# A change to a kernel

A Trainium2 kernel in raw Bass. Each change is traced through the code before it is run; then its result is given, and at the end why.

## The inputs

From the reference program:

~~~python
D_MODEL = 2048
BATCH = 1
SEQ = 256
DEPTH = 1
DEC_BATCH = 8
DEC_SEQ = 1
PAST_LEN = 2048
PAGE_SIZE = 128
N_HEADS = 8
HEAD_DIM = 64
V_DIM = 2 * HEAD_DIM
ATTN_QK_WIDTH = N_HEADS * 2 * HEAD_DIM
ATTN_V_WIDTH = N_HEADS * V_DIM
SSM_WIDTH = D_MODEL // 2
SSM_GROUP = 16
N_GROUPS = SSM_WIDTH // SSM_GROUP
STATE_DIM = 64
D_FF = 5504
CONV_W = 3
NUM_BUCKETS = 32
MAX_EXACT = NUM_BUCKETS // 2
MAX_DISTANCE = 128
Q_BLOCK = 128
LN_EPS = 1e-5
NEG_INF = -1e30
Q_END = ATTN_QK_WIDTH
K_END = 2 * ATTN_QK_WIDTH
V_END = K_END + ATTN_V_WIDTH
U_END = V_END + SSM_WIDTH
GA_END = U_END + D_MODEL
IN_WIDTH = GA_END + D_MODEL
kernel_name = 'diffattn_s5_gated_convffn_deepnorm_step'
~~~

The reference program's inputs, by name, type and shape:

~~~text
x_prompt: float32 [1, 256, 2048]
x_sample: float32 [8, 1, 2048]
cache_k: float32 [1, 160, 128, 8, 2, 64]
cache_v: float32 [1, 160, 128, 8, 128]
state_ssm_re: float32 [1, 8, 64, 64]
state_ssm_im: float32 [1, 8, 64, 64]
state_conv: float32 [1, 8, 2, 11008]
page_table: int32 [8, 16]
rel_bias: float32 [32, 8]
w_in: float32 [1, 2048, 8192]
lambda_q1: float32 [1, 64]
lambda_k1: float32 [1, 64]
lambda_q2: float32 [1, 64]
lambda_k2: float32 [1, 64]
subln_g: float32 [1, 128]
ssm_a_re: float32 [1, 64, 64]
ssm_a_im: float32 [1, 64, 64]
ssm_log_dt: float32 [1, 64]
ssm_b_re: float32 [1, 64, 64, 16]
ssm_b_im: float32 [1, 64, 64, 16]
ssm_c_re: float32 [1, 64, 16, 64]
ssm_c_im: float32 [1, 64, 16, 64]
ssm_d: float32 [1, 1024]
w_glu: float32 [1, 1024, 1024]
w_proj_attn: float32 [1, 1024, 2048]
w_proj_ssm: float32 [1, 1024, 2048]
w_out: float32 [1, 2048, 2048]
ln1_g: float32 [1, 2048]
ln1_b: float32 [1, 2048]
w_up: float32 [1, 2048, 11008]
conv_w: float32 [1, 3, 11008]
conv_b: float32 [1, 11008]
w_down: float32 [1, 5504, 2048]
ln2_g: float32 [1, 2048]
ln2_b: float32 [1, 2048]
~~~

## The kernel

This version passes the check below. Parts that the changes do not touch are left out, as marked.

~~~python
from contextlib import ExitStack
import numpy as np
import concourse.bass as bass
from concourse import mybir
ALU = mybir.AluOpType
ACT = mybir.ActivationFunctionType
AX = mybir.AxisListType
F32 = mybir.dt.float32
I32 = mybir.dt.int32
F32R = mybir.dt.float32r
P = 128
D = 2048
T = 256
B = 8
N = T + B
H = 8
HD = 64
PAGES = 16
POOL_PAGES = 160
KW = H * 2 * HD
SW = 1024
G = 64
S = 64
C = 16
PAIRS = G // 2
FF = 5504
FT = FF // P
KT = D // P
HT = SW // P
NB = 32
SLOTS = 4
# ... lines 32 to 40 left out
OH_TOEP, OH_PAGE, OH_NEW = 0, 384, 384 + PAGES * P
# ... lines 42 to 60 left out
def wait(eng, sem, value):
    if isinstance(value, int) and value <= 0:
        return
    eng.wait_ge(sem, value)
class Chain:
# ... lines 66 to 71 left out
    def wait(self, n=None):
        wait(self.eng, self.sem, self.base + (self.n if n is None else n))
# ... lines 74 to 76 left out
    def leave(self, turns):
        assert self.n == self.per, (self.n, self.per)
        self.base, self.n = self.outer + turns * self.per, 0
def build(nc, a, out, scratch):
    with ExitStack() as ctx:
        def sb(name, cols, dt=F32, rows=P):
# ... lines 83 to 85 left out
        w_in, w_glu, w_pa, w_ps, w_out, w_up, w_down = (
# ... lines 87 to 101 left out
        GATES = 2 * KT * N
# ... lines 103 to 110 left out
        gd = sb("gates", 11264)
        big = sb("big", FT * N)
        mm = sb("matrices", KT * N)
        att = sb("att", H * N)
# ... lines 115 to 117 left out
        par_rows = sb("parameter_rows", 4 * P)
# ... lines 119 to 121 left out
        q_s = sb("q_sample", H * B)
# ... lines 123 to 125 left out
        ln_rows = xf[:, 0:4 * P]
        score, prob = mm[:, KW:KW + 272], mm[:, KW + 272:KW + 544]
        multiples_i = q_s[:, 0:32].bitcast(I32)
        bank = [ctx.enter_context(nc.psum_tensor(f"bank{i}", [P, 512], F32)) for i in range(8)]
        def slot(j, kt):
            return ring[:, (j * KT + kt) * P:(j * KT + kt + 1) * P]
# ... lines 132 to 137 left out
        def xtile(k):
            return xt[:, k * N:(k + 1) * N]
        x3 = xt[:, :].rearrange("p (k n) -> p k n", n=N)
        x_rows = big[:, 0:3 * D].rearrange("p (c d) -> p c d", c=3)
        k_ring = [big[:, i * KW:(i + 1) * KW] for i in range(4)]
# ... lines 143 to 147 left out
        gate = gd[:, 0:GATES]
# ... lines 149 to 159 left out
        u_all = gcut(HT * N)
        q_t, k_t, v_t, u_t = gcut(N), gcut(N), gcut(N), gcut(N)
        s_sb, p_sb = gcut(768), gcut(768)
        p_diff, p_diff_t = gcut(384), gcut(384)
        v_rows, k_rows = gcut(256), gcut(256)
# ... lines 165 to 171 left out
        mst = bcut(512)
        ang = bcut(2048)
        MT = mm[:, 0:HT * 512].rearrange("p (t c) -> p t c", t=HT)
# ... lines 175 to 181 left out
        def sems(*names):
            return [sem(n) for n in names]
        wh_ready, wh_used, wl_ready, hn_ready = sems("weights_hi_ready", "weights_hi_used", "weights_lo_ready",
                                                     "h_unsplit_ready")
        ring_in = sems(*(f"weights_in{j}" for j in range(SLOTS)))
        k_in = sems(*(f"k_in{j}" for j in range(4)))
        v_in = sems(*(f"v_in{j}" for j in range(4)))
        xs_in, tab_in, par_in, st_in = sems("x_in", "table_in", "params_in", "state_in")
        rows_in, b_in, c_in, x0_in, page_in = sems("scan_rows_in", "b_in", "c_in", "x0_in", "pages_in")
        toep_out, toep_in = sems("toeplitz_out", "toeplitz_in")
        kv_stored, out_stored, upr_stored, y_stored = sems("kv_stored", "out_stored", "up_rows_stored", "y_stored")
        x_zero, rel_ready, const_ready, mt_zero = sems("x_rows_zeroed", "rel_ready", "constants_ready", "matrices_zeroed")
        bpad_zero, mult_ready = sems("b_padding_zeroed", "angle_multiples")
        tr, tr_used = sems("setup_transposed", "setup_copied")
        s5_tr, s5_used, s5_act, s5_dve = sems("s5_transposed", "s5_copied", "s5_act_steps", "s5_dve_steps")
        kv_zero, lam_exp = sems("kv_new_zeroed", "lambda_exp")
        pool_c, dve_c, act_c = sems("pool_chain", "dve_chain", "act_chain")
        slot_done, z_read, zv_read = sems("m_tiles_done", "m_tiles_read_by_act", "m_tiles_read_by_dve")
        kt_done, kt_read, vt_done, vt_read = sems("k_transposed", "k_rows_copied", "v_transposed", "v_rows_copied")
# ... lines 201 to 208 stand in the diff
            "diag_q_ready", "q_broadcast", "q_broadcast_copied", "kq_ready", "kq_reduced")
        smax_ready, gmax_ready, ssub_ready, sexp_ready, lsum_ready, lsum_done, spv_done, v_used, o_read = sems(
            "page_max_ready", "global_max_ready", "shifted_ready", "sample_exp_ready", "page_sum_ready",
            "denominator_ready", "sample_pv_done", "v_pages_used", "sample_out_read")
        w_ready, o_copied, ocomb_done = sems("map_weights_ready", "sample_pv_copied", "sample_out_done")
        gelu_act, gelu_dve = sems("gelu_act", "gelu_dve")
        sq_ready, ms_done, root_ready, att_ready, glu_t, ssm_ready, merged_ready, r_ready = sems(
            "squares_ready", "mean_squares", "roots_ready", "att_ready", "glu_tanh", "ssm_ready", "merged_ready",
            "residual_ready")
        mean_done, cent_ready, csq_ready, var_done, std_ready, norm_ready, h_ready = sems(
            "mean_done", "centred", "centred_squares", "var_done", "std_ready", "normalised", "h_ready")
        tap0, tap_done, th_ready, th_used, hid_ready = sems("tap0", "taps_done", "tanh_ready", "tanh_used", "hidden_ready")
        upt_done, upt_read, yt_done, yt_read = sems(
            "up_rows_transposed", "up_rows_copied", "y_transposed", "y_copied")
        block = ctx.enter_context(nc.Block())
        L1, L2 = 4 * H, 8 * H
        GLU, PROJ, OUT = L2 + HT, L2 + HT + KT, L2 + HT + 2 * KT
        UP = OUT + 2 * FT
        SPLIT_UP, SPLIT_DOWN = OUT - GLU, UP - GLU
        @block.sync
        def _(sp):
            def load_slot(n, j, *parts, split=False):
                if split:
                    sp.wait_ge(wl_ready, n - SLOTS - GLU + 1)
                else:
                    wait(sp, slot_done, n - SLOTS + 1)
                k0 = 0
                for w, rows, col in parts:
                    src = w[0:rows, bass.ds(col, P)].rearrange("(k p) m -> p k m", p=P)
                    sp.dma_start(slot3(j, k0, k0 + rows // P), src).then_inc(ring_in[j], 16)
                    k0 += rows // P
# ... lines 240 to 251 left out
            for n, name in enumerate(("ssm_c_re", "ssm_c_im")):
                rows = c_rows[:, n * 1024:(n + 1) * 1024].rearrange("p (t e s) -> p t e s", t=HT, e=2)
# ... lines 254 to 279 left out
            sp.dma_start(mm[0:NB + 1, 0:OH_COLS], a["buckets"]).then_inc(tab_in, 16)
            sp.wait_ge(rel_ready, 1)
            sp.dma_start(small[0:NB, 32:32 + H], a["rel_bias"]).then_inc(tab_in, 16)
            sp.dma_start(page_no[0:1, :], a["page_table"].rearrange("(o b) g -> o (b g)", o=1)).then_inc(page_in, 16)
            sp.dma_start(out["conv_sample"][0, :, 0, :], a["state_conv"][0, :, 1, :]).then_inc(out_stored, 16)
            load_slot(2, 2, (w_in, D, 2 * SW))
            load_slot(3, 3, (w_in, D, 3 * SW))
            sp.wait_ge(tr_used, 22)
            sp.dma_start(scratch, toep_rows[0:H, :].unsqueeze(1).to_broadcast([H, P, 384])).then_inc(toep_out, 16)
            sp.wait_ge(toep_out, 16)
            b3 = bias.rearrange("p (h x) -> p h x", h=H)
            sp.dma_start(b3[:, :, 0:256],
                         bass.AP(scratch.tensor, P - 1, [[383, P], [384 * P, H], [1, 256]])).then_inc(toep_in, 16)
# ... lines 293 to 317 stand in the diff
                    if values:
# ... lines 319 to 326 stand in the diff
            for r, name in enumerate(("ssm_re_sample", "ssm_im_sample")):
                for h in range(2):
                    sp.dma_start(out[name][h * P:(h + 1) * P, :],
# ... lines 330 to 332 left out
            load_batch(1, True, True)
            with sp.Fori(2, B) as b:
                load_batch(b, True, True)
            load_batch(B, False, True)
            with sp.Fori(0, HT // 4) as i:
                for j in range(4):
                    load_slot(L2 + 4 * i + j, j, (w_glu, SW, i * 4 * P + j * P))
            def load_proj(i, split=True):
                for j in range(4):
                    load_slot(GLU + 4 * i + j, j, (w_pa, SW, i * 4 * P + j * P), (w_ps, SW, i * 4 * P + j * P),
                              split=split)
            load_proj(0, False)
            with sp.Fori(1, KT // 4) as i:
# ... lines 346 to 353 left out
            def store_up(n, pairs):
                sp.wait_ge(upt_read, n + 1)
                for v in range(2):
                    rows = up_rows.rearrange("r (q v m) -> r v q m", q=2, v=2)[:, v, 0:pairs, :]
                    cols = bass.ds(v * FF + n * 2 * P, pairs * P)
# ... lines 359 to 381 left out
            for c in range(3):
                sp.wait_ge(yt_read, 4 * c + 4)
                rows = big[:, c * D:(c + 1) * D]
# ... lines 385 to 393 left out
        def _(pool):
# ... lines 395 to 407 left out
            pool.tensor_copy(small[:, 320:352], multiples_i[:, 0:32]).then_inc(mult_ready, 1)
            pool.memset(kv_new[:, :], 0.0).then_inc(bpad_zero, 1)
            pool.wait_ge(tr, 24)
            pool.memset(MT[:, :, 256:512], 0.0).then_inc(mt_zero, 1)
# ... lines 412 to 415 left out
            pool.wait_ge(s5_used, 10)
            ang4 = ang.rearrange("p (r q e) -> p r q e", r=2, q=PAIRS)
            def rotation(t, p):
                n = 4 * t + p
                def fine(r):
                    return ang4[:, r, bass.ds(n, 1), 0:16].to_broadcast([P, 16, 16])
                def coarse(r):
                    return ang4[:, r, bass.ds(n, 1), 16:32].rearrange("p o e -> p e o").to_broadcast([P, 16, 16])
                cos, sin = (tab[p % 2][:, r * 256:(r + 1) * 256].rearrange("p (a b) -> p a b", a=16) for r in range(2))
                t1, t2, t3, t4 = (ptmp[:, k * 256:(k + 1) * 256].rearrange("p (a b) -> p a b", a=16) for k in range(4))
                wait(pool, tab_ready, n)
                ch.did(pool.tensor_tensor(t1, coarse(0), fine(0), ALU.mult))
                ch.did(pool.tensor_tensor(t2, coarse(1), fine(1), ALU.mult))
                ch.did(pool.tensor_tensor(t3, coarse(1), fine(0), ALU.mult))
                ch.did(pool.tensor_tensor(t4, coarse(0), fine(1), ALU.mult))
                wait(pool, xs_ready, n - 1)
                ch.wait()
# ... lines 433 to 441 stand in the diff
                ch.enter(t, 1, 20)
                s5_tile(t)
            ch.leave(HT - 1)
            pool.wait_ge(c_done, 4 * HT)
            pool.wait_ge(xf_read, 4 * HT)
            def score_products(b):
                for p in range(PAGES + 1):
                    if p < PAGES:
                        pool.wait_ge(k_in[p % 4], 16 * (4 * b + p // 4 + 1))
# ... lines 451 to 453 left out
                    keys = k_ring[p % 4] if p < PAGES else k_new
                    pool.tensor_tensor(kq[p % 2], keys, q_all, ALU.mult).then_inc(kq_ready, 1)
                pool.wait_ge(smax_ready, b + 1)
                pool.partition_all_reduce(small[:, 528:544], small[:, 512:528], P,
                                          bass.bass_isa.ReduceOp.max).then_inc(gmax_ready, 1)
            for b in range(B):
                score_products(b)
            def low(m, off, k_tiles):
                pool.wait_ge(wh_ready, m + 1)
                pool.wait_ge(slot_done, GLU + m - 1)
                cols = slice((off % 2) * KT * P, (off % 2) * KT * P + k_tiles * P)
                pool.tensor_tensor(w_lo[:, cols].bitcast(F32R), slot3(off % SLOTS, 0, k_tiles).rearrange("p k m -> p (k m)"),
                                   w_hi[:, cols], ALU.subtract).then_inc(wl_ready, 1)
            with pool.Fori(0, SPLIT_DOWN // 4) as i:
# ... lines 468 to 471 left out
            with pool.Fori(0, KT // 4) as i:
# ... lines 473 to 476 left out
        def _(pe):
            def transpose(dst, src):
                k = src.shape[0]
                return pe.transpose(dst, src, ident[0:k, 0:k])
            pe.wait_ge(const_ready, 7)
            pe.wait_ge(xs_in, 32)
            for k in range(KT):
                wait(pe, tr_used, k - 3)
# ... lines 485 to 520 stand in the diff
            last.then_inc(s5_tr, 1)
            pe.wait_ge(c_in, 64)
            for k in range(4):
                wait(pe, s5_used, k - 2)
                for t in range(2):
                    for r in range(2):
                        at = r * 1024 + (2 * k + t) * P
# ... lines 528 to 533 stand in the diff
                last = transpose(bank[5][:, k * PAIRS:(k + 1) * PAIRS], yg[0:PAIRS, (9 + k) * P:(10 + k) * P])
            last.then_inc(s5_tr, 1)
            pe.wait_ge(s5_dve, 4)
            for k in range(4):
                pe.wait_ge(s5_used, 3 + k)
                for t in range(2):
                    for r in range(2):
                        at = r * 1024 + (2 * k + t) * P
# ... lines 542 to 561 stand in the diff
                pe.matmul(bank[6][:, 0:N], mst[rows, 0:P], u_t[rows, :], start=True, stop=True)
                pe.matmul(bank[7][:, 0:N], mst[rows, P:2 * P], u_t[rows, :], start=True, stop=True).then_inc(b_done, 1)
# ... lines 564 to 569 stand in the diff
                                     x_st[p % 2][:, r * N:(r + 1) * N], start=(r == 0), stop=(r == 1))
                last.then_inc(c_done, 1)
            def scores(i):
                pe.wait_ge(z_read, 4 * i + 2)
                wait(pe, pv_read, i)
                wait(pe, max_ready, i)
                for j in range(2):
                    rows = slice(64 * j, 64 * j + 64)
                    pe.matmul(bank[4 + j][:, 0:256], q_t[rows, P:2 * P], k_t[rows, 0:T], start=True, stop=True)
                    last = pe.matmul(bank[4 + j][:, 256:384], q_t[rows, 0:P], k_t[rows, 0:P], start=True, stop=True)
                last.then_inc(sc_done, 1)
            def to_rows(src, done, free, count):
                wait(pe, free, count)
# ... lines 583 to 628 stand in the diff
            for r in range(2):
                last = transpose(bank[2][0:PAIRS, r * P:(r + 1) * P], xf4[:, r, 0, :])
            last.then_inc(xft, 1)
# ... lines 632 to 638 left out
            pe.wait_ge(y_ready, HT)
            pe.wait_ge(pv_read, H)
# ... lines 641 to 645 left out
            def gate_part(b, r, c):
                if c == 0:
                    pe.wait_ge(z_read, L1 + 4 * b + r - 1)
                    pe.wait_ge(ring_in[r], 16 * (H + b + 1))
                for k in range(4 * c, 4 * c + 4):
                    last = pe.matmul(bank[r % 2][:, 0:N], slot(r, k), xtile(k), start=(k == 0), stop=(k == KT - 1))
                if c == 3:
                    last.then_inc(slot_done, 1)
# ... lines 654 to 657 left out
            def page_pv(b, p):
# ... lines 659 to 663 left out
                values = v_ring[p % 4] if p < PAGES else v_new
                for g in range(2):
                    last = pe.matmul(bank[4 + g][0:16, :], prob[:, p * 16:(p + 1) * 16], values[:, g * 512:(g + 1) * 512],
                                     start=(p == 0), stop=(p == PAGES))
                last.then_inc(v_used if p < PAGES else spv_done, 1)
# ... lines 669 to 676 left out
            def decode(b, scored, summed, more=True):
                if summed:
                    denominators(b - 1)
                for r in range(4):
# ... lines 681 to 687 stand in the diff
                if summed:
                    page_pv(b - 1, PAGES)
                    combine(b - 1)
# ... lines 691 to 693 left out
            with pe.Fori(2, B - 1) as b:
# ... lines 695 to 704 left out
            y_tiles = [yg[:, k * N:(k + 1) * N] for k in range(HT)]
            pe.wait_ge(gelu_dve, 2)
            with pe.Fori(0, 2) as i:
                for j in range(4):
                    pe.wait_ge(z_read, L2 + 4 * i + j - 1)
# ... lines 710 to 791 left out
            for c in range(3):
                for g in range(4):
                    n = 4 * c + g
                    wait(pe, yt_read, n - 3)
                    for k in range(4):
                        if c == 0:
                            pe.wait_ge(h_ready, KT + 4 * g + k + 1)
                        tile = xtile(4 * g + k)[:, c * P:min(N, (c + 1) * P)]
# ... lines 800 to 802 left out
        def _(act):
            def copy(dst, src, scale=1.0):
                return act.activation(dst, src, ACT.Copy, scale=scale)
# ... lines 806 to 812 left out
            act.wait_ge(s5_dve, 2)
            act.activation(row(6), row(10), ACT.Sin, scale=TWO_PI_DOWN).then_inc(s5_act, 1)
            act.activation(row(7), row(5), ACT.Sin, scale=-TWO_PI_DOWN, bias=small[0:PAIRS, 4:5]).then_inc(s5_act, 1)
# ... lines 816 to 827 stand in the diff
            act.wait_ge(s5_dve, 7)
            for r, src in enumerate((att[:, 1024:2048], att[:, 0:1024])):
                if r == 0:
                    act.activation(ang[:, 0:1024], src, ACT.Sin, scale=-TWO_PI_DOWN, bias=small[:, 4:5]).then_inc(s5_act, 1)
                else:
# ... lines 833 to 839 stand in the diff
                     x_st[p % 2].rearrange("p (r n) -> p r n", r=2)[:, :, T - 1:N]).then_inc(xf_read, 1)
            def exps(i):
                act.wait_ge(max_ready, i + 1)
                wait(act, pd_ready, i)
                for blk, cols in enumerate((slice(0, 256), slice(256, 384))):
                    for j in range(2):
                        k = 2 * blk + j
                        src = s_sb[:, 384 * j + cols.start:384 * j + cols.stop]
                        dst = p_sb[:, 384 * j + cols.start:384 * j + cols.stop]
# ... lines 849 to 896 stand in the diff
            copy(x0_rows[:, :], bank[5][:, :]).then_inc(xft_read, 1)
            gelu_t = mm[:, H * N:2 * H * N]
            act.wait_ge(y_ready, HT)
            act.wait_ge(mst_ready, HT)
            act.activation(gelu_t, yg[:, :], ACT.Square).then_inc(gelu_act, 1)
            act.wait_ge(gelu_dve, 1)
            act.activation(gelu_t, gelu_t, ACT.Tanh, scale=0.7978845608028654).then_inc(gelu_act, 1)
            def query(b):
                act.wait_ge(qb_done, b + 1)
                wait(act, kq_ready, 17 * b)
                copy(q_all[:, 0:512], bank[2][:, :], HD ** -0.5)
                copy(q_all[:, 512:1024], bank[3][:, :], HD ** -0.5).then_inc(qb_ready, 1)
            def copy_sums(b):
                act.wait_ge(spv_done, b + 1)
                wait(act, ocomb_done, b)
                copy(o_rows[:, 0:512], bank[4][0:16, :])
                copy(o_rows[:, 512:1024], bank[5][0:16, :]).then_inc(o_copied, 1)
# ... lines 914 to 920 stand in the diff
                    act.activation(gate[:, bass.ds((4 * b + r) * N, N)], bank[r % 2][:, 0:N], ACT.Tanh,
                                   scale=0.5).then_inc(z_read, 1)
                if summed:
# ... lines 924 to 926 left out
            query(0)
            decode(0, False)
            with act.Fori(1, B - 1) as b:
# ... lines 930 to 934 left out
            act.activation(sq, att[:, :], ACT.Square).then_inc(sq_ready, 1)
# ... lines 936 to 939 left out
            def high(g, off, branch=False, k_tiles=KT):
                g, j = g + off // SLOTS, off % SLOTS
                base = 16 * (2 * H + 2)
                act.wait_ge(ring_in[j], (g + 1) * 32 + base if branch else (g + 1) * 16 + base + 16 * 4)
                wait(act, wh_used, 4 * g + j - 1)
                wait(act, wl_ready, 4 * g + j - 1)
                act.activation(w_hi[:, (j % 2) * KT * P:(j % 2) * KT * P + k_tiles * P].bitcast(F32R),
                               slot3(j, 0, k_tiles).rearrange("p k m -> p (k m)"), ACT.Copy).then_inc(wh_ready, 1)
            for j in range(HT):
                act.wait_ge(slot_done, L2 + j + 1)
                wait(act, ssm_ready, j - 1)
                act.activation(big[:, 4352 + (j % 2) * N:4352 + (j % 2 + 1) * N], bank[j % 2][:, 0:N], ACT.Tanh,
                               scale=0.25).then_inc(z_read, 1)
                if j >= HT - 2:
                    high(0, j - HT + 2, True)
            def norm(ln):
# ... lines 956 to 961 left out
                for k in range(KT):
# ... lines 963 to 965 left out
                    act.activation(xtile(k) if ln else h_tmp[k % 4], xtile(k), ACT.Identity,
                                   scale=ln_par[:, 32 * ln + k:32 * ln + k + 1],
# ... lines 968 to 1006 left out
            first = SPLIT_DOWN // 4
# ... lines 1008 to 1017 left out
        def _(dve):
# ... lines 1019 to 1063 left out
            for k in range(4):
                dve.wait_ge(s5_tr, 2 + k)
                src = bank[4 + (1 + k) % 4][:, :].rearrange("p (t r q g c) -> p t r q g c", t=2, r=2, q=4, g=2)
                dst = MT[:, 2 * k:2 * k + 2, 256:512].rearrange("p t (r q g c) -> p t r q g c", r=2, q=4, g=2)
                for t in range(2):
                    for g in range(2):
                        rows = slice(64 * g, 64 * g + 64)
# ... lines 1071 to 1081 left out
            for r, ((x, y), op) in enumerate((((fr, fi), ALU.subtract), ((fi, fr), ALU.add))):
                ch.did(dve.tensor_tensor(w0, b_re, x, ALU.mult))
                link(dve.tensor_tensor(w1, b_im, y, ALU.mult))
                for g in range(2):
                    rows = slice(64 * g, 64 * g + 64)
                    dst = kv_new[rows, r * 1024:(r + 1) * 1024].rearrange("p (q c) -> p q c", c=2 * C)[:, :, g * C:(g + 1) * C]
# ... lines 1088 to 1119 left out
            def states(t, p):
                n = 4 * t + p
                q = bass.ds(n, 1)
                def par(k):
                    return scan_par[:, bass.ds(k * PAIRS + n, 1)]
                def old(r):
                    return x04[:, r, :, q].rearrange("p b o -> p (b o)")
                cos, sin = tab[p % 2][:, 0:256], tab[p % 2][:, 256:512]
                re, im = bank[6], bank[7]
                x_re, x_im = x_st[p % 2][:, 0:N], x_st[p % 2][:, N:2 * N]
                s_re, s_im = small[:, 400:408], small[:, 408:416]
                dve.wait_ge(tab_ready, n + 1)
                dve.wait_ge(b_done, n + 1)
                wait(dve, xs_ready, n)
                ch.did(dve.tensor_tensor(rot[0], re[:, 0:T], cos, ALU.mult))
                n1 = ch.did(dve.tensor_tensor(rot[1], im[:, 0:T], sin, ALU.mult))
                ch.did(dve.tensor_tensor(rot[2], im[:, 0:T], cos, ALU.mult))
                n2 = ch.did(dve.tensor_tensor(rot[3], re[:, 0:T], sin, ALU.mult))
                ch.did(dve.scalar_tensor_tensor(s_re, old(0), par(2), re[:, T:N], ALU.mult, ALU.add))
                dve.scalar_tensor_tensor(s_im, old(1), par(2), im[:, T:N], ALU.mult, ALU.add).then_inc(b_read, 1)
                ch.wait(n1)
                n1 = ch.did(dve.tensor_tensor(z_re, rot[0], rot[1], ALU.add))
                ch.wait(n2)
                n2 = ch.did(dve.tensor_tensor(z_im, rot[2], rot[3], ALU.subtract))
                decay = par(0).to_broadcast([P, T])
                ch.wait(n1)
                n1 = ch.did(dve.tensor_tensor_scan(y_re, decay, z_re, 0.0, ALU.mult, ALU.add))
                ch.wait(n2)
                n2 = ch.did(dve.tensor_tensor_scan(y_im, decay, z_im, 0.0, ALU.mult, ALU.add))
                wait(dve, c_done, n - 1)
                wait(dve, xf_read, n - 1)
                dve.wait_ge(b_read, n + 1)
                ch.did(dve.scalar_tensor_tensor(x_re[:, T:N], old(1), par(6), s_re, ALU.mult, ALU.add))
                ch.did(dve.scalar_tensor_tensor(x_im[:, T:N], old(0), par(3), s_im, ALU.mult, ALU.add))
                ch.wait(n1)
                ch.did(dve.tensor_tensor(rot[0], y_re, cos, ALU.mult))
                ch.did(dve.tensor_tensor(rot[2], y_re, sin, ALU.mult))
                ch.wait(n2)
                n1 = ch.did(dve.tensor_tensor(rot[1], y_im, sin, ALU.mult))
                n2 = ch.did(dve.tensor_tensor(rot[3], y_im, cos, ALU.mult))
                ch.wait(n1)
                ch.did(dve.tensor_tensor(x_re[:, 0:T], rot[0], rot[1], ALU.subtract))
                ch.wait(n2)
                dve.tensor_tensor(x_im[:, 0:T], rot[2], rot[3], ALU.add).then_inc(xs_ready, 1)
            def maxima(i):
                dve.wait_ge(sc_done, i + 1)
                wait(dve, exp_done, i)
                for j in range(2):
                    n1 = ch.did(dve.scalar_tensor_tensor(
                        s_sb[:, 384 * j:384 * (j + 1)], bank[4 + j][:, 0:384], HD ** -0.5,
                        bias3[:, bass.ds(i, 1), :].rearrange("p o x -> p (o x)"), ALU.mult, ALU.add))
                ch.wait(n1)
                s3 = s_sb.rearrange("p (j x) -> p j x", j=2)
                ch.did(dve.tensor_reduce(small[:, 420:422], s3[:, :, 0:256], AX.X, ALU.max, negate=True))
                dve.tensor_reduce(small[:, 422:424], s3[:, :, 256:384], AX.X, ALU.max, negate=True).then_inc(max_ready, 1)
            def differences(i):
                dve.wait_ge(exp_done, i + 1)
                wait(dve, pdt_done, i)
                link(dve.reciprocal(small[:, 428:432], small[:, 424:428]))
                second = small[:, 428:432].rearrange("p (k j) -> p k j", j=2)[:, :, 1]
                n1 = ch.did(dve.tensor_scalar(second, second, small[:, 25:26], None, ALU.mult))
                ch.did(dve.tensor_scalar(p_diff[:, 0:256], p_sb[:, 0:256], small[:, 428:429], None, ALU.mult))
                n2 = ch.did(dve.tensor_scalar(p_diff[:, 256:384], p_sb[:, 256:384], small[:, 430:431], None, ALU.mult))
                ch.wait(n2)
                ch.did(dve.scalar_tensor_tensor(p_diff[:, 0:256], p_sb[:, 384:640], small[:, 429:430],
                                                p_diff[:, 0:256], ALU.mult, ALU.add))
                dve.scalar_tensor_tensor(p_diff[:, 256:384], p_sb[:, 640:768], small[:, 431:432],
                                         p_diff[:, 256:384], ALU.mult, ALU.add).then_inc(pd_ready, 1)
            def y_out(t):
                dve.wait_ge(c_done, 4 * t + 4)
# ... lines 1190 to 1212 stand in the diff
            link(dve.tensor_scalar(gelu_t, gelu_t, 0.044715, 1.0, ALU.mult, ALU.add))
            dve.tensor_tensor(gelu_t, gelu_t, yg[:, :], ALU.mult).then_inc(gelu_dve, 1)
            def diag(b):
                wait(dve, qb_done, b)
                query = q_s[:, :].rearrange("p (h b) -> p h b", h=H)[:, :, bass.ds(b, 1)].to_broadcast([P, H, P])
                dve.tensor_tensor(diag_q.rearrange("p (h m) -> p h m", h=H),
                                  ident[:, :].unsqueeze(1).to_broadcast([P, H, P]), query, ALU.mult).then_inc(dq_ready, 1)
# ... lines 1220 to 1225 left out
            def sample_out(b):
                dve.wait_ge(ocomb_done, b + 1)
                dst = att[:, :].rearrange("p (h n) -> p h n", h=H)[:, :, bass.ds(T + b, 1)].rearrange("p h o -> p (h o)")
                dve.tensor_copy(dst, bank[6][:, 0:H]).then_inc(o_read, 1)
            def decode(b, summed, more=True):
                if summed:
# ... lines 1232 to 1282 left out
            for j in range(HT):
                dve.wait_ge(z_read, L2 + j + 1)
                cols = slice(j * N, (j + 1) * N)
# ... lines 1286 to 1329 left out
            for k in range(KT):
                dve.wait_ge(hn_ready, k + 1)
                cols = slice(k * N, (k + 1) * N)
# ... lines 1333 to 1378 left out
            for c in range(3):
                rows = min(P, N - c * P)
# ... lines 1381 to 1415 left out
~~~

## The check

Each version is built for the chip and then run in the instruction-level simulator with its race detector on. The run must end, and the outputs must be finite and agree with the reference within bounds. A version can fail by a data race, a semaphore race, a deadlock, NaN or inf, wrong values, a read of memory that it has not written, or a refusal by the build. The simulator fills memory that was never written with NaN and refuses most reads of bytes that still belong to an earlier tile.

## Change 1, to the kernel above

~~~diff
--- before.py
+++ after.py
@@ -201,8 +201,8 @@
         sc_done, max_ready, exp_done = sems("scores_done", "max_ready", "exp_done")
         pd_ready, pdt_done, pdt_read, pv_done, pv_read = sems(
             "p_diff_ready", "p_diff_transposed", "p_diff_copied", "pv_done", "pv_read")
-        mst_ready, tab_ready, b_done, b_read, xs_ready, c_done, xf_read, y_ready = sems(
-            "matrices_staged", "rotation_ready", "bu_done", "bu_read", "states_ready", "y_sums_done",
+        mstb_ready, mst_ready, tab_ready, b_done, b_read, xs_ready, c_done, xf_read, y_ready = sems(
+            "matrices_b_staged", "matrices_c_staged", "rotation_ready", "bu_done", "bu_read", "states_ready", "y_sums_done",
             "final_states_read", "y_ready")
         xft, xft_read = sems("final_states_transposed", "final_states_copied")
         dq_ready, qb_done, qb_ready, kq_ready, kq_read = sems(
@@ -293,25 +293,27 @@
             sp.dma_start(b3[:, :, 256:384],
                          bass.AP(scratch.tensor, 2 * P - 1, [[383, P], [384 * P, H], [1, P]])).then_inc(toep_in, 16)
             def store_head(i):
-                sp.wait_ge(kt_read, i + 1)
-                sp.wait_ge(vt_read, i + 1)
-                for rows, name in ((k_rows, "k_prompt"), (v_rows, "v_prompt")):
+                for rows, name, copied in ((k_rows, "k_prompt", kt_read), (v_rows, "v_prompt", vt_read)):
+                    sp.wait_ge(copied, i + 1)
                     sp.dma_start(out[name].rearrange("(c p) k -> p c k", p=P)[:, :, bass.ds(i * P, P)],
                                  rows.rearrange("p (c d) -> p c d", c=2)).then_inc(kv_stored, 16)
+            def load_gate(b, r):
+                load_slot(L1 + 4 * b + r, r, (w_in, D, 4 * SW + b * 4 * P + r * P))
             with sp.Fori(1, H) as i:
                 load_head(i)
                 store_head(i - 1)
+            for r in range(4):
+                load_gate(0, r)
             ck = a["cache_k"][0].rearrange("n p h j d -> n p (h j d)")
             cv = a["cache_v"][0].rearrange("n p h e -> n p (h e)")
             def load_page(cache, ring4, arrived, b, p):
                 page = sp.value_load(page_no[0:1, bass.ds(b * PAGES + p, 1)], min_val=0, max_val=POOL_PAGES - 1)
                 sp.dma_start(ring4[p % 4], cache[bass.ds(page, 1)].rearrange("o p k -> (o p) k")
                              ).then_inc(arrived[p % 4], 16)
-            def load_batch(b, keys, values):
-                for p in range(PAGES):
-                    if keys and p % 4 == 0:
-                        r = p // 4
-                        load_slot(L1 + 4 * b + r, r, (w_in, D, 4 * SW + b * 4 * P + r * P))
+            def load_batch(b, keys, values, gates=True):
+                for p in range(0 if gates or not keys else 4, PAGES):
+                    if keys and gates and p % 4 == 0:
+                        load_gate(b, p // 4)
                     if keys:
                         wait(sp, kq_ready, 17 * b + p - 3 if p >= 4 else 17 * (b - 1) + 12 + p + 1)
                         load_page(ck, k_ring, k_in, b, p)
@@ -319,8 +321,10 @@
                         wait(sp, v_used, PAGES * (b - 1) + p - 3)
                         load_page(cv, v_ring, v_in, b - 1, p)
             sp.wait_ge(page_in, 16)
-            load_batch(0, True, False)
+            for p in range(4):
+                load_page(ck, k_ring, k_in, 0, p)
             store_head(H - 1)
+            load_batch(0, True, False, gates=False)
             sp.wait_ge(xft_read, 2)
             for r, name in enumerate(("ssm_re_prompt", "ssm_im_prompt")):
                 sp.dma_start(out[name], par_rows[0:PAIRS, r * P:(r + 1) * P]).then_inc(out_stored, 16)
@@ -433,9 +437,14 @@
                 ch.did(pool.tensor_tensor(cos, t1, t2, ALU.subtract))
                 pool.tensor_tensor(sin, t3, t4, ALU.add).then_inc(tab_ready, 1)
             def s5_tile(t):
+                wait(pool, b_done, 4 * t)
+                pool.tensor_copy(mst[:, 0:256], MT[:, bass.ds(t, 1), 0:256].rearrange("p o c -> p (o c)")
+                                 ).then_inc(mstb_ready, 1)
+                rotation(t, 0)
                 wait(pool, c_done, 4 * t)
-                pool.tensor_copy(mst, MT[:, bass.ds(t, 1), :].rearrange("p o c -> p (o c)")).then_inc(mst_ready, 1)
-                for p in range(4):
+                pool.tensor_copy(mst[:, 256:512], MT[:, bass.ds(t, 1), 256:512].rearrange("p o c -> p (o c)")
+                                 ).then_inc(mst_ready, 1)
+                for p in range(1, 4):
                     rotation(t, p)
             s5_tile(0)
             with pool.Fori(1, HT) as t:
@@ -485,36 +494,50 @@
                 for c in range(3):
                     last = transpose(bank[k % 4][:, c * P:(c + 1) * P], x_rows[:, c, k * P:(k + 1) * P])
                 last.then_inc(tr, 1)
+            def m_tile(j, dst, arrived, rhs):
+                pe.wait_ge(ring_in[j], arrived)
+                k_tiles = len(rhs)
+                for k in range(k_tiles):
+                    last = pe.matmul(dst[:, 0:N], slot(j, k), rhs[k], start=(k == 0), stop=(k == k_tiles - 1))
+                last.then_inc(slot_done, 1)
+            x_tiles = [xtile(k) for k in range(KT)]
+            def z_tile(i, j):
+                wait(pe, z_read, 4 * i + j - 1)
+                m_tile(j, bank[j % 2], 16 * (i + 1), x_tiles)
+            pe.wait_ge(tr_used, KT)
+            z_tile(0, 0)
+            z_tile(0, 1)
             pe.wait_ge(par_in, 12 * 16)
-            pe.wait_ge(tr_used, 13)
             for w in range(4):
-                last = transpose(bank[0][:, w * 2 * FT:(w + 1) * 2 * FT], par_rows[0:2 * FT, w * P:(w + 1) * P])
+                last = transpose(bank[4][:, w * 2 * FT:(w + 1) * 2 * FT], par_rows[0:2 * FT, w * P:(w + 1) * P])
             last.then_inc(tr, 1)
-            pe.wait_ge(tr_used, 14)
             for w in range(4):
-                last = transpose(bank[1][:, w * KT:(w + 1) * KT], ln_rows[0:KT, w * P:(w + 1) * P])
+                last = transpose(bank[5][:, w * KT:(w + 1) * KT], ln_rows[0:KT, w * P:(w + 1) * P])
             last.then_inc(tr, 1)
             pe.wait_ge(st_in, 16)
             for g in range(3):
-                pe.wait_ge(tr_used, 15 + g)
+                if g == 2:
+                    pe.wait_ge(tr_used, KT + 1)
                 for f in range(32 * g, min(32 * g + 32, 2 * FT)):
-                    last = transpose(bank[(18 + g) % 4][:, (f % 32) * 16:(f % 32) * 16 + 16],
+                    last = transpose(bank[4 + (18 + g) % 4][:, (f % 32) * 16:(f % 32) * 16 + 16],
                                      st_rows[:, f * P:(f + 1) * P])
                 last.then_inc(tr, 1)
             pe.wait_ge(tab_in, 32)
             rel = small[0:NB + 1, 32:32 + H]
             pe.wait_ge(tr_used, 18)
-            pe.matmul(bank[1][0:H, 0:384], rel, mm[0:NB + 1, OH_TOEP:OH_TOEP + 384], start=True, stop=True).then_inc(tr, 1)
+            pe.matmul(bank[5][0:H, 0:384], rel, mm[0:NB + 1, OH_TOEP:OH_TOEP + 384], start=True, stop=True).then_inc(tr, 1)
             pe.wait_ge(tr_used, 19)
             for p in range(PAGES):
-                last = pe.matmul(bank[2][:, p * H:(p + 1) * H], mm[0:NB + 1, OH_PAGE + p * P:OH_PAGE + (p + 1) * P],
+                last = pe.matmul(bank[6][:, p * H:(p + 1) * H], mm[0:NB + 1, OH_PAGE + p * P:OH_PAGE + (p + 1) * P],
                                  rel, start=True, stop=True)
             last.then_inc(tr, 1)
             pe.wait_ge(tr_used, 20)
             for b in range(B):
-                last = pe.matmul(bank[3][:, b * H:(b + 1) * H], mm[0:NB + 1, OH_NEW + b * P:OH_NEW + (b + 1) * P],
+                last = pe.matmul(bank[7][:, b * H:(b + 1) * H], mm[0:NB + 1, OH_NEW + b * P:OH_NEW + (b + 1) * P],
                                  rel, start=True, stop=True)
             last.then_inc(tr, 1)
+            z_tile(0, 2)
+            pe.wait_ge(tr_used, 24)
             pe.wait_ge(x0_in, 64)
             for k in range(4):
                 last = transpose(bank[4][:, k * P:(k + 1) * P], x0_rows[:, k * P:(k + 1) * P])
@@ -528,6 +551,7 @@
                         last = transpose(bank[4 + (1 + k) % 4][:, (2 * t + r) * P:(2 * t + r + 1) * P],
                                          c_rows[:, at:at + P])
                 last.then_inc(s5_tr, 1)
+            z_tile(0, 3)
             pe.wait_ge(s5_dve, 3)
             pe.wait_ge(s5_used, 2)
             for k in range(7):
@@ -542,20 +566,8 @@
                         last = transpose(bank[4 + (6 + k) % 4][:, (2 * t + r) * P:(2 * t + r + 1) * P],
                                          kv_new[:, at:at + P])
                 last.then_inc(s5_tr, 1)
-            def m_tile(j, dst, arrived, rhs):
-                pe.wait_ge(ring_in[j], arrived)
-                k_tiles = len(rhs)
-                for k in range(k_tiles):
-                    last = pe.matmul(dst[:, 0:N], slot(j, k), rhs[k], start=(k == 0), stop=(k == k_tiles - 1))
-                last.then_inc(slot_done, 1)
-            x_tiles = [xtile(k) for k in range(KT)]
-            pe.wait_ge(tr_used, 24)
-            pe.wait_ge(s5_used, 10)
-            def z_tile(i, j):
-                wait(pe, z_read, 4 * i + j - 1)
-                m_tile(j, bank[j % 2], 16 * (i + 1), x_tiles)
             def bu(t, p):
-                pe.wait_ge(mst_ready, t + 1)
+                pe.wait_ge(mstb_ready, t + 1)
                 pe.wait_ge(z_read, 4 * t + 4)
                 wait(pe, b_read, 4 * t + p)
                 rows = slice(32 * p, 32 * p + 32)
@@ -564,6 +576,7 @@
             def cx(t, p):
                 pe.wait_ge(xs_ready, 4 * t + p + 1)
                 if p == 0:
+                    pe.wait_ge(mst_ready, t + 1)
                     wait(pe, y_ready, t)
                 for r in range(2):
                     last = pe.matmul(bank[3][32 * p:32 * p + 32, 0:N], mst[:, (2 + r) * P + 32 * p:(2 + r) * P + 32 * p + 32],
@@ -583,46 +596,46 @@
                 transpose(bank[2][:, 0:P], src[:, 0:P])
                 transpose(bank[2][:, P:2 * P], src[:, P:2 * P])
                 transpose(bank[2][0:B, 2 * P:3 * P], src[:, T:N]).then_inc(done, 1)
-            def prompt_pv(i):
+            def keys_to_rows(i):
+                to_rows(k_t, kt_done, pdt_read, i)
+            def values_to_rows(i):
+                pe.wait_ge(z_read, 4 * i + 3)
+                to_rows(v_t, vt_done, kt_read, i + 1)
+            def p_diff_rows(i):
                 pe.wait_ge(pd_ready, i + 1)
                 pe.wait_ge(vt_read, i + 1)
                 for k, at in enumerate((256, 0, P)):
                     last = transpose(bank[2][:, k * P:(k + 1) * P], p_diff[:, at:at + P])
                 last.then_inc(pdt_done, 1)
+            def prompt_pv(i):
                 pe.wait_ge(pdt_read, i + 1)
                 pe.matmul(bank[4][:, 0:T], v_rows[:, 0:P], p_diff_t[:, 0:T], start=True, stop=False)
                 pe.matmul(bank[4][:, P:T], v_rows[:, P:2 * P], p_diff_t[:, T:T + P], start=False, stop=True).then_inc(pv_done, 1)
-            def head(i, s5):
+            def head(i, first=False, last=False):
                 t = i - 1
                 z_tile(i, 0)
-                if s5:
-                    bu(t, 0)
-                z_tile(i, 1)
-                if s5:
-                    cx(t, 0)
-                    bu(t, 1)
-                z_tile(i, 2)
-                scores(i)
-                if s5:
-                    cx(t, 1)
-                    bu(t, 2)
-                z_tile(i, 3)
-                to_rows(k_t, kt_done, pdt_read, i)
-                pe.wait_ge(z_read, 4 * i + 3)
-                to_rows(v_t, vt_done, kt_read, i + 1)
-                if s5:
-                    cx(t, 2)
-                    bu(t, 3)
-                prompt_pv(i)
-                if s5:
-                    cx(t, 3)
-            head(0, False)
-            head(1, True)
+                if not first:
+                    cx(t - 1, 3)
+                values_to_rows(i - 1)
+                bu(t, 0)
+                for j in range(1, 4):
+                    z_tile(i, j)
+                    if j == 3:
+                        p_diff_rows(i - 1)
+                    cx(t, j - 1)
+                    bu(t, j)
+                prompt_pv(i - 1)
+                if not last:
+                    keys_to_rows(i)
+                    scores(i)
+            pe.wait_ge(s5_used, 10)
+            keys_to_rows(0)
+            scores(0)
+            head(1, first=True)
             with pe.Fori(2, H) as i:
-                head(i, True)
-            for p in range(4):
-                bu(HT - 1, p)
-                cx(HT - 1, p)
+                head(i)
+            head(H, last=True)
+            cx(HT - 1, 3)
             pe.wait_ge(xf_read, 4 * HT)
             pe.wait_ge(pdt_read, H)
             xf4 = xf[:, :].rearrange("p (r c q) -> p r c q", r=2, c=9)
@@ -681,7 +694,7 @@
                     if scored and more and r == 3:
                         broadcast_q(b + 1)
                     for c in range(4):
-                        if scored:
+                        if scored and summed:
                             gate_part(b, r, c)
                         if summed:
                             page_pv(b - 1, 4 * r + c)
@@ -816,12 +829,37 @@
             for k in range(KT):
                 act.wait_ge(tr, k + 1)
                 copy(xtile(k), bank[k % 4][:, 0:N]).then_inc(tr_used, 1)
+            q_s3 = q_s[:, :].rearrange("p (h b) -> p h b", h=H)
+            def copy_q(i):
+                act.wait_ge(slot_done, 4 * i + 1)
+                wait(act, sc_done, i)
+                copy(q_t, bank[0][:, 0:N])
+                copy(q_s3[:, bass.ds(i, 1), :].rearrange("p o b -> p (o b)"), bank[0][:, T:N]).then_inc(z_read, 1)
+            def copy_k(i):
+                act.wait_ge(slot_done, 4 * i + 2)
+                wait(act, kt_done, i)
+                copy(k_t, bank[1][:, 0:N]).then_inc(z_read, 1)
+            def copy_v(i):
+                act.wait_ge(slot_done, 4 * i + 3)
+                wait(act, vt_done, i)
+                copy(v_t, bank[0][:, 0:N]).then_inc(z_read, 1)
+            def copy_u(i):
+                act.wait_ge(slot_done, 4 * i + 4)
+                wait(act, b_done, 4 * i)
+                copy(u_t, bank[1][:, 0:N])
+                copy(u_all[:, bass.ds(i * N, N)], bank[1][:, 0:N]).then_inc(z_read, 1)
             for n, (dst, rows, cols) in enumerate((
                     (conv_par[:, :], P, 8 * FT), (ln_par[:, :], P, 4 * KT), (conv_state[:, 0:512], P, 512),
                     (conv_state[:, 512:1024], P, 512), (conv_state[:, 1024:2 * FT * 16], P, 2 * FT * 16 - 1024),
                     (toep_rows[0:H, :], H, 384), (bias_pg[:, :], P, PAGES * H), (bias_nw[:, :], P, B * H))):
                 act.wait_ge(tr, KT + n + 1)
-                copy(dst, bank[n % 4][0:rows, 0:cols]).then_inc(tr_used, 1)
+                copy(dst, bank[4 + n % 4][0:rows, 0:cols]).then_inc(tr_used, 1)
+                if n == 4:
+                    act.wait_ge(mult_ready, 1)
+                    copy_q(0)
+                    copy_k(0)
+            copy_v(0)
+            copy_u(0)
             act.wait_ge(par_in, 12 * 16)
             act.wait_ge(s5_dve, 6)
             act.activation(small[:, 28:30], small[:, 26:28], ACT.Exp).then_inc(lam_exp, 1)
@@ -833,7 +871,6 @@
                     act.activation(ang[:, 1024:2048], src, ACT.Sin, scale=TWO_PI_DOWN).then_inc(s5_act, 1)
             act.wait_ge(kv_zero, 1)
             xf4 = xf[:, :].rearrange("p (r c q) -> p r c q", r=2, c=9)
-            q_s3 = q_s[:, :].rearrange("p (h b) -> p h b", h=H)
             def final_states(t, p):
                 act.wait_ge(xs_ready, 4 * t + p + 1)
                 copy(xf4[:, :, :, bass.ds(4 * t + p, 1)].rearrange("p r c o -> p r (c o)"),
@@ -849,48 +886,45 @@
                         last = act.activation(dst, src, ACT.Exp, bias=small[:, 420 + k:421 + k],
                                               accum_out=small[:, 424 + k:425 + k])
                 last.then_inc(exp_done, 1)
-            def head(i, s5):
-                t = i - 1
-                act.wait_ge(slot_done, 4 * i + 1)
-                wait(act, sc_done, i)
-                copy(q_t, bank[0][:, 0:N])
-                copy(q_s3[:, bass.ds(i, 1), :].rearrange("p o b -> p (o b)"), bank[0][:, T:N]).then_inc(z_read, 1)
-                act.wait_ge(slot_done, 4 * i + 2)
-                wait(act, kt_done, i)
-                copy(k_t, bank[1][:, 0:N]).then_inc(z_read, 1)
-                if s5:
-                    final_states(t, 0)
-                act.wait_ge(slot_done, 4 * i + 3)
-                wait(act, vt_done, i)
-                copy(v_t, bank[0][:, 0:N]).then_inc(z_read, 1)
-                if s5:
-                    final_states(t, 1)
+            def first_gate(r):
+                act.wait_ge(slot_done, L1 + r + 1)
+                act.activation(gate[:, r * N:(r + 1) * N], bank[r % 2][:, 0:N], ACT.Tanh, scale=0.5).then_inc(z_read, 1)
+            def key_rows(i):
                 act.wait_ge(kt_done, i + 1)
                 wait(act, kv_stored, 32 * i)
                 copy(k_rows, bank[2][:, 0:256])
                 copy(k_new[0:B, bass.ds(i * P, P)], bank[2][0:B, 256:384]).then_inc(kt_read, 1)
+            def value_rows(i):
                 act.wait_ge(vt_done, i + 1)
                 wait(act, pv_done, i)
+                act.wait_ge(kv_stored, 32 * i + 16)
                 copy(v_rows, bank[2][:, 0:256])
                 copy(v_new[0:B, bass.ds(i * P, P)], bank[2][0:B, 256:384]).then_inc(vt_read, 1)
-                exps(i)
-                if s5:
-                    final_states(t, 2)
-                act.wait_ge(slot_done, 4 * i + 4)
-                wait(act, b_done, 4 * i)
-                copy(u_t, bank[1][:, 0:N])
-                copy(u_all[:, bass.ds(i * N, N)], bank[1][:, 0:N]).then_inc(z_read, 1)
-                act.wait_ge(pdt_done, i + 1)
+            def head(i, first=False, last=False):
+                t = i - 1
+                first_gate(0) if last else copy_q(i)
+                if not first:
+                    final_states(t - 1, 3)
+                value_rows(i - 1)
+                first_gate(1) if last else copy_k(i)
+                final_states(t, 0)
+                exps(i - 1)
+                first_gate(2) if last else copy_v(i)
+                final_states(t, 1)
+                act.wait_ge(pdt_done, i)
                 copy(p_diff_t, bank[2][:, 0:384]).then_inc(pdt_read, 1)
-                act.wait_ge(pv_done, i + 1)
-                copy(att[:, bass.ds(i * N, T)], bank[4][:, 0:T]).then_inc(pv_read, 1)
-                if s5:
-                    final_states(t, 3)
-            head(0, False)
-            with act.Fori(1, H) as i:
-                head(i, True)
-            for p in range(4):
-                final_states(HT - 1, p)
+                final_states(t, 2)
+                first_gate(3) if last else copy_u(i)
+                act.wait_ge(pv_done, i)
+                copy(att[:, bass.ds((i - 1) * N, T)], bank[4][:, 0:T]).then_inc(pv_read, 1)
+                if not last:
+                    key_rows(i)
+            key_rows(0)
+            head(1, first=True)
+            with act.Fori(2, H) as i:
+                head(i)
+            head(H, last=True)
+            final_states(HT - 1, 3)
             act.wait_ge(xft, 1)
             copy(par_rows[0:PAIRS, 0:2 * P], bank[2][0:PAIRS, 0:2 * P]).then_inc(xft_read, 1)
             act.wait_ge(xft, 2)
@@ -914,7 +948,8 @@
             def decode(b, summed=True, more=True):
                 if not summed:
                     act.wait_ge(kv_stored, 32 * H)
-                for r in range(4):
+                    query(1)
+                for r in range(4 if summed else 0):
                     if r == 3 and more:
                         query(b + 1)
                     act.wait_ge(slot_done, L1 + 4 * b + r + 1)
@@ -1190,23 +1225,22 @@
                 dve.scalar_tensor_tensor(yg[:, bass.ds(t * N, N)], u_all[:, bass.ds(t * N, N)],
                                          small[:, bass.ds(16 + t, 1)], bank[3][:, 0:N], ALU.mult, ALU.add
                                          ).then_inc(y_ready, 1)
-            def head(i):
-                states(i - 1, 0)
-                states(i - 1, 1)
-                maxima(i)
-                states(i - 1, 2)
-                differences(i)
-                states(i - 1, 3)
-                y_out(i - 1)
-            maxima(0)
-            differences(0)
-            head(1)
-            with dve.Fori(2, H) as i:
+            def head(i, first=False):
+                t = i - 1
+                if not first:
+                    states(t - 1, 3)
+                    y_out(t - 1)
+                states(t, 0)
+                maxima(i - 1)
+                states(t, 1)
+                differences(i - 1)
+                states(t, 2)
+            head(1, first=True)
+            with dve.Fori(2, H + 1) as i:
                 ch.enter(i, 2, 4 * 16 + 3 + 5)
                 head(i)
-            ch.leave(H - 2)
-            for p in range(4):
-                states(HT - 1, p)
+            ch.leave(H - 1)
+            states(HT - 1, 3)
             y_out(HT - 1)
             gelu_t = mm[:, H * N:2 * H * N]
             dve.wait_ge(gelu_act, 1)
~~~

### Trace

1. The hunks, in order.
 - Semaphores: new `mstb_ready` beside `mst_ready`.
 - SP: `store_head` waits per store; `load_gate` is split out; gate tiles 32..35 load before the pages; four key pages go ahead of `store_head(H - 1)`.
 - Pool: `mst` is copied in two halves, on `b_done` and on `c_done`.
 - PE: `m_tile`/`z_tile` move up, tile-0 matmuls mix with setup, setup banks become 4..7, heads are skewed by one, `head(H, last=True)` does batch 0's gates.
 - ACT: `copy_q/k/v/u`, `first_gate`, `key_rows`, `value_rows`, and `decode(0)` without gates.
 - DVE: the head is rotated, its loop runs to H+1.

2. Setup banks. PE writes banks 4, 5, 6, 7, 4, 5, 6, 7 for n = 0..7. ACT reads `bank[4 + n % 4]`, the same list. Reuse of 4 waits `tr_used` KT+1 = 17 (n=0 copied), 5 waits 18, 6 waits 19, 7 waits 20. The x0 transpose into bank 4 waits 24. `z_tile(0, 0)` and `(0, 1)` write banks 0 and 1 after `tr_used` 16, so every x copy is over. No bank is shared.

3. Can the early tile-0 work deadlock setup? ACT at n=4 has `tr` 21, then waits `mult_ready` and slot_done 1 and 2, which PE issues before its parameter transposes. Pool raises `mult_ready` before its own `tr` 24 wait. `z_tile(0, 2)` needs `z_read` 1 and slot 2, whose printed load stands before SP's `tr_used` 22 wait. `copy_u(0)` needs slot_done 4, behind the C transposes; those need at most `s5_used` 1. No printed ACT line raises `s5_used`. ACT's `lam_exp` follows `s5_dve` 6, while the C transposes precede PE's `s5_dve` 3 wait, so they do not need the exp. The first slot loads and part of DVE setup are left out; nothing printed makes a cycle.

4. What does `copy_q(0)` overwrite? `q_s` holds `multiples_i`; `mult_ready` comes from its printed reader. `q_t` and `k_t` lie in `gd`. The setup placement in `gd` is left out; the state-row transposes are at least finished at `tr` 21. `k_new`, used as padded B, is first written by ACT in `key_rows(0)`, after `kv_zero`.

5. Head 1 by hand. PE: `keys_to_rows(0)` and `scores(0)` after `s5_used` 10, with `z_read` 2 already met by `z_tile(0, 3)`. `z_tile(1, 0)` needs `z_read` 3. `values_to_rows(0)` needs `kt_read` 1 from `key_rows(0)`. `bu(0, 0)` needs `mstb_ready` 1 and `z_read` 4. ACT: `copy_q(1)` (slot_done 5, sc_done 1), `value_rows(0)`, `copy_k(1)` (slot_done 6), `final_states(0, 0)`, `exps(0)`. DVE gives xs_ready 1 and max_ready 1 in that order. `copy_v(1)` needs slot_done 7, behind `cx(0, 0)` and `bu(0, 1)`. DVE then does `states(0, 1)` and `differences(0)`; PE's `p_diff_rows(0)` takes pd_ready 1, ACT gives pdt_read 1. `states(0, 2)` wants b_done 3, issued at j=2. `copy_u(1)` wants b_done 4, issued at j=3 before `prompt_pv(0)`. `key_rows(1)` takes kt_done 2 after pdt_read 1. The trip closes.

6. Head 2. `z_tile(2, 0)` needs `z_read` 7; `cx(0, 3)` needs xs_ready 4 from `states(0, 3)`, whose b_done is 4, c_done 2, xf_read 2. `y_out(0)` takes c_done 4. Pool copies B at b_done 4 and C at c_done 4, while `rotation(1, 0)` needs only xs_ready 3. `bu(1, 0)` needs mstb_ready 2, `z_read` 8. `cx(1, 0)` needs mst_ready 2 and y_ready 1. All producers come earlier.

7. Scores now follow `keys_to_rows`, so `kt_done` no longer covers the scores read of `k_t`. Does `copy_k(i+1)` race it? ACT runs `copy_q(i+1)` first, which waits `sc_done` i+1, so the read has ended. `u_t` has `b_done`, `v_t` has `vt_done`.

8. Bank 2 rotates: keys wait `pdt_read`, values wait `kt_read`, p_diff waits `vt_read`. Bank 4: `scores(i)` waits `pv_read` i; `prompt_pv(i-1)` follows pd_ready i, hence the maxima read. `p_diff_t` is rewritten after an earlier `pv_done` wait.

9. `kv_stored`: at `value_rows(i)` exactly 32i+16 have been issued, because the v store waits `vt_read` i+1. At `key_rows(i)` exactly 32i have been issued. The Trainium skill's DMA page warns that in-flight DMAs sharing a semaphore can fill each other's count; here each wait needs every increment issued so far, so no partial sum satisfies it.

10. SP at the end. `load_gate(0, r)` waits slot_done 29+r, all in head 7. `store_head(6)` needs vt_read 7, from ACT head 7 after `z_tile(7, 0)`, already loaded. `z_tile(8, j)` waits 16·9 on `ring_in[j]`, which the gate loads supply. Page waits for p < 4 at b = 0 were negative before, so none is lost; pages now start later in slot_done. Pages 4..15 follow.

11. Last head. `first_gate(r)` waits slot_done 33+r and raises `z_read` to 36, which `gate_part(1, 0)` expects (35). Gate 0..3 covers `gd[:, 0:1056]`. The printed cuts after `gate` start with `u_all`, 2112 columns; they sum to 2112+1056+1536+768+512 = 5984, more than 11264−8448, so some overlap is certain. The cut base is left out; if it is column 0 and `bias` is cut first, the bytes are the `bias` of heads 0..2, last read by `maxima(2)` in DVE head 3, before xs_ready 27 which ACT has awaited. That closes under that base.

12. Decode 0. PE skips gates where `summed` is false, ACT runs `query(1)` with no gate loop, SP omits gate loads via `gates=False`. Batch 1's `load_gate` waits slot_done 33+r, met by head 8. `query(1)` wants kq_ready 17, so pages 4..15, whose SP lines follow `store_head(H - 1)`; vt_read 8 comes earlier.

13. Counts. DVE per trip: four states of 16, maxima 3, differences 5; turns for 2..8 are 7 = `H - 1`. Pool keeps 20: the copies use `then_inc`. `states(7, 3)` and `y_out(7)` close the tail, as do `cx(HT - 1, 3)` and `final_states(HT - 1, 3)`. New copies are SBUF on Pool, PSUM on ACT: legal.

14. Forecast: no fault follows from the printed lines. The riskiest access is `first_gate` into `gd` over the attention buffers, held by the xs_ready waits in `final_states`; next are the early `copy_q`/`copy_k` writes, held by `tr` 21 and `mult_ready`. A race on an unseen alias is the main residual. A pass is expected.

Verdict before the run: it passes the check (chance of passing: 77 in 100).

### Result

The version passed the check.

## Why change 1 passed

A near version failed with a data race:

~~~text
RaceCondition: Single-core race (core 0)
WRITE(q_sample) without proper synchronization with prior op READ(q_sample) which is Pool instruction #18, but this WRITE is only synchronized with Pool instructions through #15.
Prior Instruction I-2271 :  PL TensorCopy wait:S[pool_chain]>=3 out=[dt.float32@small_set+320:[[592, 128], [1, 32]]] in=[dt.int32@q_sample_set:[[64, 128], [1, 32]]]  update:S[angle_multiples]++1
Current Instruction I-8705 : ACT Activation out=[dt.float32@q_sample_set:[[64, 128], [1, 8]]] in=[dt.float32@bank0_set+256:[[512, 128], [1, 8]], 0, 1, 0] func=ActivationFunctionType.Copy  update:S[m_tiles_read_by_act]++1
~~~

From that version to this one:

~~~diff
--- before.py
+++ after.py
@@ -856,4 +856,5 @@
                 copy(dst, bank[4 + n % 4][0:rows, 0:cols]).then_inc(tr_used, 1)
                 if n == 4:
+                    act.wait_ge(mult_ready, 1)
                     copy_q(0)
                     copy_k(0)
~~~

The place that could most easily break is the new early `copy_q(0)` inside the setup-copy loop on ACT. Its second copy writes `q_s` through `q_s3`. `multiples_i` is `q_s[:, 0:32].bitcast(I32)`, which Pool reads in `pool.tensor_copy(small[:, 320:352], multiples_i[:, 0:32]).then_inc(mult_ready, 1)`. The PE count awaited at n == 4 (`tr` 21) and `slot_done` 1 say nothing of that Pool read. `act.wait_ge(mult_ready, 1)` does, because the increment sits on the reading instruction itself.

The near version lacks exactly that line. Its message names the pair: the WRITE of `q_sample` by I-8705, which updates `m_tiles_read_by_act`, and the READ by I-2271, Pool instruction #18, which updates `angle_multiples`. ACT was ordered only through Pool #15.

In the kernel before the change `copy_q`'s code stood in `head(0, False)`, after ACT's `act.wait_ge(s5_dve, 7)`. That chain likely contains the angle multiples; the DVE line awaiting `mult_ready` is left out.

The deciding rule comes from the message and the code: a write must be ordered after the last read of the same bytes, on another engine, by a wait that covers that read.

The trace in hindsight. The forecast was right. Step 4 decided it: "`mult_ready` comes from its printed reader", which is the pair in the near version's message; step 14 ranks that access second, behind `first_gate`.

Recounted and true: the DVE state has 16 counted steps and the trips 2..8 make 7; `kv_stored` is 32i + 16; the gate reaches `z_read` 36; the cuts sum to 5984 against 2816 columns.

Step 11 rested on a guess, column 0 as the cut base; step 3 on left-out setup lines; step 4 on the unprinted setup layout of `gd` and alias of `k_new`. The pass settles, for the simulator, that no detected race or deadlock comes from these. The chip was not run.

To carry over. When a copy is moved earlier into setup, list every alias of its destination (here a `bitcast` view used as setup scratch) and check that the moved write waits on the last reader on each other engine, since the waits it used to stand behind no longer cover it.
